# A change to a kernel

A Trainium2 kernel in raw Bass for eight cores. Each change is traced through the code before it is run; then its result is given, and at the end why.

## The inputs

From the reference program:

~~~python
D_MODEL = 1024
BATCH = 4
SEQ = 8192
DEPTH = 1
D_MIX = D_MODEL
D_CONV = D_MIX // 2
CONV_GROUPS = 8
CONV_GROUP_DIM = D_CONV // CONV_GROUPS
CONV_K_MIX = 3
DN_HEADS = 4
DN_HEAD_DIM = (D_MIX - D_CONV) // DN_HEADS
DN_QK = DN_HEADS * DN_HEAD_DIM
DN_V = DN_HEADS * DN_HEAD_DIM
CONV_K_QKV = 4
CHUNK = 64
FFN_HIDDEN = ((8 * D_MODEL // 3 + 255) // 256) * 256
N_MOD = 6
EPS = 1e-6
P_IN = 3 * D_CONV + 2 * DN_QK + 2 * DN_V + 2 * DN_HEADS
def setup_inputs(seed: int = 0) -> dict:
    key = jax.random.key(seed)
    ks = jax.random.split(key, 20)
    f32 = jnp.float32
    L, D = DEPTH, D_MODEL
    def normal(k, shape, scale):
        return jax.random.normal(k, shape, f32) * scale
    dt = jnp.exp(jax.random.uniform(ks[12], (L, DN_HEADS), f32) * (math.log(0.1) - math.log(0.001)) + math.log(0.001))
    return {
        'x': normal(ks[0], (BATCH, SEQ, D), 1.0),
        'c': normal(ks[1], (BATCH, D), 1.0),
        'w_ada': normal(ks[2], (L, D, N_MOD * D), 0.5 * D ** -0.5),
        'b_ada': normal(ks[3], (L, N_MOD * D), 0.02),
        'w_ada_final': normal(ks[4], (D, 2 * D), 0.5 * D ** -0.5),
        'b_ada_final': normal(ks[5], (2 * D,), 0.02),
        'g_norm_mix': 1.0 + normal(ks[6], (L, D), 0.1),
        'g_norm_ffn': 1.0 + normal(ks[7], (L, D), 0.1),
        'g_norm_final': 1.0 + normal(ks[8], (D,), 0.1),
        'w_in': normal(ks[9], (L, D, P_IN), D ** -0.5),
        'conv_w_mix': normal(ks[10], (L, CONV_K_MIX, D_CONV), CONV_K_MIX ** -0.5),
        'conv_w_qkv': normal(ks[11], (L, CONV_K_QKV, 2 * DN_QK + DN_V), CONV_K_QKV ** -0.5),
        'a_log': jnp.log(jax.random.uniform(ks[13], (L, DN_HEADS), f32, minval=1.0, maxval=16.0)),
        'dt_bias': dt + jnp.log(-jnp.expm1(-dt)),
        'g_conv_out': 1.0 + normal(ks[14], (L, D_CONV), 0.1),
        'g_dn_out': 1.0 + normal(ks[15], (L, DN_HEAD_DIM), 0.1),
        'w_out': normal(ks[16], (L, D_MIX, D), D_MIX ** -0.5),
        'w_gate_up': normal(ks[17], (L, D, 2 * FFN_HIDDEN), D ** -0.5),
        'w_down': normal(ks[18], (L, FFN_HIDDEN, D), FFN_HIDDEN ** -0.5),
    }
~~~

## The kernel

This version passes the check below. Parts that the changes do not touch are left out, as marked.

~~~python
import numpy as np
from contextlib import ExitStack
import concourse.bass as bass
import concourse.mybir as mybir
from concourse.bass_utils import run_bass_kernel_spmd
F32 = mybir.dt.float32
BF = mybir.dt.bfloat16
AF = mybir.ActivationFunctionType
ALU = mybir.AluOpType
AX = mybir.AxisListType
P = 128
D = 1024
TB = 512
# ... lines 14 to 27 left out
    def tick(self, *key, by=1):
        self.n += by
        self.now[key] = self.n
        return self.sem, by
    def dma(self, *key):
        return self.tick(*key, by=16)
    def at(self, *key):
        return self.sem, (1 if self.known is None else self.known[key])
# ... lines 36 to 46 left out
    at = [((i + 0.5) / len(a), n, i) for n, a in enumerate(lists) for i in range(len(a))]
    return [lists[n][i] for _, n, i in sorted(at)]
def emit(nblk_own, nblk_pre, known, counts):
    nc = bass.Bass("TRN2", target_bir_lowering=False)
    NTOK_OWN = nblk_own * TB
    NTOK_PRE = nblk_pre * TB
# ... lines 53 to 88 left out
    with ExitStack() as es:
        evs = []
        def ev(name):
            e = Ev(nc, es, name, known)
            evs.append(e)
            return e
# ... lines 95 to 113 left out
        cwq = sb("cwq", [P, 12, 4])
# ... lines 115 to 132 left out
        h1T = sb("h1T", [P, 8, TB], BF)
        modbc = sb("modbc", [P, 2, D])
        sh_o, gs_o = modbc[:, 0, :], modbc[:, 1, :]
        arena = sb("arena", [P, 28992])
# ... lines 137 to 149 left out
        qkvp = carve(3120, BF, 12)
# ... lines 151 to 159 left out
        kT, ktok, v, M = ([carve(1024, BF), s1[:, 1024 * i:1024 * i + 1024].bitcast(BF).rearrange("p (a b) -> p a b", a=4)]
                          for i in range(4))
        qT, W, T, Q, attn = (carve(1024, BF) for _ in range(5))
        Ef = carve(1024, F32, 2)
# ... lines 164 to 174 left out
        def set_of(b):
            return 0 if b >= nblk_pre else (nblk_pre - b) % 2
        def c4(tile, c):
            return tile[:, c, :].rearrange("p (a b) -> p a b", a=4)
        def full(b):
            return b >= nblk_pre
        ada_jobs = [(w_ada_d, 0, "pp", 0), (w_ada_d, 1, "pp", 1), (w_ada_d, 2, "gate", 0), (w_ada_d, 5, "gate", 1),
                    (w_ada_d, 3, "pp", 2), (w_ada_d, 4, "pp", 3), (w_adaf_d, 0, "mod", 0), (w_adaf_d, 1, "mod", 1)]
        NADA = 16
        NFOLD = 30
        NCAST = 48
        nad = min(nblk_pre - 1, 6)
        ncb = nblk_pre - 1
        f0 = min(2, nblk_pre - 1)
        nfb = nblk_pre - f0
        ada_of = [list(range(4 + 12 * b // nad, 4 + 12 * (b + 1) // nad)) if b < nad else [] for b in range(nblk_pre)]
        cast_of = [list(range(NCAST * b // ncb, NCAST * (b + 1) // ncb)) if b < ncb else [] for b in range(nblk_pre)]
        fold_of = [list(range(NFOLD * (b - f0) // nfb, NFOLD * (b - f0 + 1) // nfb + (b == LP))) if b >= f0 else []
                   for b in range(nblk_pre)]
        const_in, cmb_in, sel_in, wab_in, kw_in, vw_in = (
            ev(n) for n in ("const_in", "cmb_in", "sel_in", "wab_in", "kw_in", "vw_in"))
        stA_in, stB_in, brow_in, gfin_in = (ev(n) for n in ("stA_in", "stB_in", "brow_in", "gfin_in"))
        fold_in = [ev("fold0_in"), ev("fold1_in")]
        fold_out = [ev("fold0_out"), ev("fold1_out")]
        cast_a, cast_g = ev("cast_a"), ev("cast_g")
        xin_in = [ev("xin%d_in" % i) for i in range(4)]
        x_out = [ev("x%d_out" % i) for i in range(NT)]
        ring_in = [ev("ring%d_in" % i) for i in range(NSLOT)]
        setup_dve, setup_pool, setup_act, crep_dve, fold_pool, bc_mm, bc_dve = (
            ev(n) for n in ("setup_dve", "setup_pool", "setup_act", "crep_dve", "fold_pool", "bc_mm", "bc_dve"))
        ssx_act, rx_pool, xs_dve, xT_mm, hT_act, hT_dve = (
            ev(n) for n in ("ssx_act", "rx_pool", "xs_dve", "xT_mm", "hT_act", "hT_dve"))
# ... lines 207 to 212 stand in the diff
        Q0_dve, y_mm, t_mm, q_mm, W_dve, T_dve, Q_act, Qf_dve = (
            ev(n) for n in ("Q0_dve", "y_mm", "t_mm", "q_mm", "W_dve", "T_dve", "Q_act", "Qf_dve"))
        m_out, m_in, lane_dve, lane_out, T_in, T0_pool = (
            ev(n) for n in ("m_out", "m_in", "lane_dve", "lane_out", "T_in", "T0_pool"))
        p_mm, R_dve, v_mm, vs_dve, vn_act, ds_mm, Sd_pool, S_dve, Sb_act = (
            ev(n) for n in ("p_mm", "R_dve", "v_mm", "vs_dve", "vn_act", "ds_mm", "Sd_pool", "S_dve", "Sb_act"))
        o_mm, osq_act, os_dve, or_pool, on_dve, ot_mm, ot_act = (
            ev(n) for n in ("o_mm", "osq_act", "os_dve", "or_pool", "on_dve", "ot_mm", "ot_act"))
        h_mm, h_act, c_mm, u_dve, uh_pool, cm_mm, cm_act, gb_mm, ya_dve, ysq_act, ys_dve, yr_pool, yn_pool = (
            ev(n) for n in ("h_mm", "h_act", "c_mm", "u_dve", "uh_pool", "cm_mm", "cm_act", "gb_mm", "ya_dve", "ysq_act",
                            "ys_dve", "yr_pool", "yn_pool"))
        z_mm, z_act, op_mm, x1_dve = (ev(n) for n in ("z_mm", "z_act", "op_mm", "x1_dve"))
        fg_mm, fu_mm, fs_act, fa_dve, fd_mm, x2_dve = (
            ev(n) for n in ("fg_mm", "fu_mm", "fs_act", "fa_dve", "fd_mm", "x2_dve"))
        fin_act, fr_pool, fin_dve, fin_pool = (ev(n) for n in ("fin_act", "fr_pool", "fin_dve", "fin_pool"))
        def win_src(g):
            return win_bf[:, g * 512:(g + 1) * 512].rearrange("(k p) c -> p k c", p=P), 8, 512
        def wgu_src(g, up):
            wd = min(512, HID - g * 512)
            c0 = (HID if up else 0) + g * 512
            return wgu_bf[:, c0:c0 + wd].rearrange("(k p) c -> p k c", p=P), 8, wd
        def wdn_src(hf, G):
            n = min(8, NHC - G * 8)
            r0 = G * 8 * P
            return wdn_bf[r0:r0 + n * P, hf * 512:(hf + 1) * 512].rearrange("(k p) c -> p k c", p=P), n, 512
        plan = []
        slot_of = {}
        def load(key, src, cast, last):
# ... lines 241 to 281 left out
        def chunk_steps(b, skew):
            seq = [("base", b)] + [(s, b, lvl) for lvl in range(4, 7) for s in ("merge_y", "merge_t")]
            seq += [("st_p", b), ("st_v", b)] + ([("st_o", b)] if full(b) else []) + [("st_s", b)]
# ... lines 285 to 293 left out
        def prep_steps(b):
            out = [("conv_k", b, 1, h) for h in range(4)]
            out += [("conv_v", b, c) for c in range(NT)]
            if full(b):
# ... lines 298 to 301 left out
            for c in range(NT):
                dec += [("decay", b, c)]
                if full(b):
# ... lines 305 to 317 left out
        def proj_kv(b):
            out = [("halo_in", b)] + [("proj", b, 1, h) for h in range(4)] + [("proj", b, 2, h) for h in range(4)] + [("ab", b)]
            if full(b) or b == LP:
                out += [("proj", b, 0, h) for h in range(4)]
            return out + [("halo_out", b)]
        def proj_rest(b):
            out = [("z_gate", b, c) for c in range(NT)] if full(b) else []
# ... lines 325 to 327 left out
            if full(b):
# ... lines 329 to 334 left out
        def order():
# ... lines 336 to 340 left out
            for b in range(NB):
                nxt_n, nxt_T = norm_steps(b + 1, 0) if b + 1 < NB else ([], [])
                prep, dec = prep_steps(b)
                if not full(b):
# ... lines 345 to 380 left out
        def col4(b, c, at):
            return scx[set_of(b)][:, at + 4 * c:at + 4 * c + 4]
# ... lines 383 to 386 left out
        def psk(key):
            return ps[bank_of[key]]
        def pbk(key):
            return psb[bank_of[key]]
        def pe_program(pe):
# ... lines 392 to 427 left out
            def project(t, wt, j, hT, c0=0):
                n = TB - c0
                for kc in range(8):
                    mm = pe.matmul(t[:, 0:n], lhsT=wt[:, kc, j * P:(j + 1) * P], rhs=hT[:, kc, c0:TB], start=(kc == 0),
                                   stop=(kc == 7))
                return mm
            def project_tok(t, wt, c):
                for kc in range(8):
                    mm = pe.matmul(t[:], lhsT=h1T[:, kc, c * P:(c + 1) * P], rhs=wt[:, kc, :], start=(kc == 0), stop=(kc == 7))
                return mm
            def proj(b, t, h):
                if h == 0:
                    if full(b) or t == 0:
                        pe.wait_ge(*rin(("pj", b, t)))
                    elif b == 0:
                        pe.wait_ge(*(kw_in if t == 1 else vw_in).at())
                    if t == 1:
                        wait_hT(b, 0)
                wt = rtile(("pj", b, t)) if full(b) or t == 0 else ring[t - 1]
                bank = take("d", ("pj", b, t, h), (pj_act if h % 2 == 0 else pj_dve).at(b, t, h))
                project(bank, wt, h, h1T, 0 if full(b) or t else TB - P).then_inc(*pj_mm.tick(b, t, h))
            def ab(b):
                t = take("d", ("ab", b), scd.at(b, "xb"))
                if b == 0:
                    pe.wait_ge(*wab_in.at())
                for tt in range(NT):
                    for kc in range(8):
                        mm = pe.matmul(t[:, tt * 8:(tt + 1) * 8], lhsT=h1T[:, kc, tt * P:(tt + 1) * P], rhs=wab[:, kc, :],
# ... lines 456 to 461 stand in the diff
                    pe.wait_ge(*setup_dve.at("diag"))
                    pe.wait_ge(*halo_pool.at(b, "in"))
                    pe.wait_ge(*pj_act.at(b, t, 2))
                    pe.wait_ge(*pj_dve.at(b, t, 3))
                cc = t * 4 + h
                for tap in range(4):
                    mm = pe.matmul(bank[:], lhsT=diagq[:, cc, tap, :], rhs=qkvp[:, cc, 5 + tap:5 + tap + TB],
                                   start=(tap == 0), stop=(tap == 3))
                mm.then_inc(*ck_mm.tick(b, t, h))
# ... lines 471 to 476 stand in the diff
                    for tap in range(4):
                        mm = pe.matmul(hs(bank, h), lhsT=qkvp[:, 8 + h, 5 + tap + c * P:5 + tap + (c + 1) * P],
                                       rhs=diagq[:, 8 + h, tap, :], start=(tap == 0), stop=(tap == 3))
                mm.then_inc(*cv_mm.tick(b, c))
            def sumsq(b):
                kt_, qt_ = M[set_of(b)], attn
                bank = take("n", ("ss", b), scd.at(b, "qe") if full(b) else sca.at(b, "lk"))
                pe.wait_ge(*ksq_dve.at(b, 1, 3))
                for t in ((1, 0) if full(b) else (1,)):
                    if t == 0:
                        pe.wait_ge(*ksq_dve.at(b, 0, 3))
                    for c in range(NT):
                        for h in range(4):
                            k_ = (1 - t) * 16 + c * 4 + h
                            mm = pe.matmul(bank[:, k_:k_ + 1], lhsT=(kt_ if t else qt_)[:, h, c * P:(c + 1) * P],
                                           rhs=onesb[:, 0:1], start=True, stop=True)
                mm.then_inc(*ss_mm.tick(b))
            def k_tok(b, c):
                take("n", ("kt", b, c), kt_act.at(b, c))
                for h in range(4):
                    pe.wait_ge(*ck_act.at(b, 1, h))
                    mm = pe.transpose(out=pbk(("kt", b, c))[:, h * P:(h + 1) * P], in_=kT[set_of(b)][:, h, c * P:(c + 1) * P],
                                      identity=identb[:])
                mm.then_inc(*kt_mm.tick(b, c))
            def scal1(b):
                t = take("n", ("gc", b), scd.at(b, "gl"))
                pe.wait_ge(*scd.at(b, "g"))
                pe.matmul(t[:, 0:16], lhsT=Uf, rhs=sc[:, CG], start=True, stop=True)
                pe.matmul(t[:, 16:32], lhsT=onesf, rhs=sc[:, CG], start=True, stop=True).then_inc(*gc_mm.tick(b))
            def rows(b):
                take("n", ("rows", b), rows_dve.at(b))
                pe.wait_ge(*scd.at(b, "split"))
                for i in range(3 if full(b) else 2):
# ... lines 510 to 512 left out
            def decay(b, c):
# ... lines 514 to 521 left out
                for h in range(4):
                    kc_ = kT[set_of(b)][:, h, c * P:(c + 1) * P]
                    mm = pe.matmul(hs(t, h), lhsT=kc_, rhs=kc_, start=True, stop=True)
                mm.then_inc(*g_mm.tick(b, c))
            def attn_(b, c):
# ... lines 527 to 536 left out
                t = take("n", ("a", b, c), attn_dve.at(b, c))
                for h in range(4):
                    pe.wait_ge(*ck_act.at(b, 0, h))
                    mm = pe.matmul(hs(t, h), lhsT=kT[set_of(b)][:, h, c * P:(c + 1) * P], rhs=qT[:, h, c * P:(c + 1) * P],
                                   start=True, stop=True)
                mm.then_inc(*a_mm.tick(b, c))
            def merge_y(b, c, lvl):
# ... lines 544 to 546 left out
                for h in range(4):
                    mm = pe.matmul(hs(t, h), lhsT=c4(M[set_of(b)], c)[:, h, :], rhs=c4(T, c)[:, h, :], start=False, stop=h == 3)
# ... lines 549 to 572 left out
            def st_p(b, c):
                t = take("n", ("p", b, c), R_dve.at(b, c))
                pe.wait_ge(*state_before(b, c))
                for h in range(4):
                    mm = pe.matmul(hs(t, h), lhsT=kT[set_of(b)][:, h, c * P:(c + 1) * P], rhs=Sbf[:, h, :],
                                   start=True, stop=True)
                mm.then_inc(*p_mm.tick(b, c))
            def st_v(b, c):
                t = take("n", ("v", b, c), vn_act.at(b, c) if full(b) else vs_dve.at(b, c))
                pe.wait_ge(*R_dve.at(b, c))
                pe.wait_ge(*Qf_dve.at(b, c))
                for h in range(4):
                    mm = pe.matmul(hs(t, h), lhsT=c4(Q, c)[:, h, :], rhs=c4(v[set_of(b)], c)[:, h, :], start=True, stop=True)
                mm.then_inc(*v_mm.tick(b, c))
            def st_o(b, c):
# ... lines 588 to 590 left out
                for h in range(4):
                    pe.matmul(hs(t, h), lhsT=qT[:, h, c * P:(c + 1) * P], rhs=Sbf[:, h, :], start=True, stop=False)
                    mm = pe.matmul(hs(t, h), lhsT=c4(attn, c)[:, h, :], rhs=c4(vnew, c % 2)[:, h, :], start=False, stop=True)
                mm.then_inc(*o_mm.tick(b, c))
            def st_s(b, c):
# ... lines 596 to 598 left out
                for h in range(4):
                    mm = pe.matmul(hs(t, h), lhsT=c4(ktok[set_of(b)], c)[:, h, :], rhs=c4(vnews, c % 2)[:, h, :],
                                   start=True, stop=True)
                mm.then_inc(*ds_mm.tick(b, c))
            def proj_h(b, j):
# ... lines 604 to 606 left out
                project(t, rtile(("h", b)), j, h1T, 0 if full(b) else TB - P).then_inc(*h_mm.tick(b, j))
            def proj_c(b, j):
# ... lines 609 to 611 left out
                project(t, rtile(("c", b)), j, h1T, 0 if full(b) else TB - P).then_inc(*c_mm.tick(b, j))
            def conv_m(b, c):
# ... lines 614 to 617 left out
                for j in range(4):
                    for tap in range(3):
                        mm = pe.matmul(hs(t, j), lhsT=ucv[:, j, 6 + tap + c * P:6 + tap + (c + 1) * P], rhs=diagm[:, j, tap, :],
                                       start=(tap == 0), stop=(tap == 2))
# ... lines 622 to 663 left out
            def ffn_down(b, hf, G):
# ... lines 665 to 667 left out
                for tt in range(NT):
                    if G == 0:
                        take("d", ("fd", b, hf, tt), x2_dve.at(b, hf, tt))
                    for j in range(n):
                        J = G * 8 + j
                        mm = pe.matmul(psk(("fd", b, hf, tt))[:], lhsT=actT[:, J, tt * P:(tt + 1) * P],
# ... lines 674 to 683 left out
        def sync_program(sp):
# ... lines 685 to 703 left out
            def setup():
                for out, in_ in ((cst[:], cst_d), (cTs[:], cT_d), (prm[:, c_negA:c_negA + 4], alog_d),
                                 (prm[:, c_dtb:c_dtb + 4], dtb_d), (prm[:, c_pm:c_pm + 1], pmask_d),
                                 (prm[:, c_gmix:c_gmix + 8], gmix_d), (bpp[:], bpp_d), (gpp[:], gpp_d), (cwm[:], cwm_d),
                                 (cwq[:], cwq_d)):
# ... lines 709 to 755 left out
            def decay(b, c):
# ... lines 757 to 759 left out
                sp.dma_start(out=M_dr[b % 2][:, c * 512:(c + 1) * 512], in_=M[set_of(b)][:, c, :]).then_inc(*m_out.dma(b, c))
            def lane_in(b):
                sp.wait_ge(*m_out.at(b, 3))
                if b:
                    sp.wait_ge(*lane_dve.at(b - 1, 8, 1))
# ... lines 765 to 769 left out
            def lane_store(b):
                sp.wait_ge(*lane_dve.at(b, "out"))
# ... lines 772 to 781 left out
            def proj(b, t, h):
                if h == 0 and (full(b) or t == 0):
# ... lines 784 to 813 left out
        def pool_program(pool):
# ... lines 815 to 818 left out
            def setup():
# ... lines 820 to 832 left out
                pool.memset(qkvp[:, :, 0:8], 0.0).then_inc(*halo_pool.tick(0, "in"))
                pool.wait_ge(*const_in.at())
                for cc in range(4, 12):
                    for j in range(4):
                        if (cc + j) % 2:
                            pool.tensor_scalar(out=diagq[:, cc, j, :], in0=identf, scalar1=cwq[:, cc, j:j + 1], scalar2=0.0,
                                               op0=ALU.mult, op1=ALU.add)
                pool.memset(halo[:], 0.0).then_inc(*setup_pool.tick("diag"))
            def mod_pp(g):
                if g == 0:
                    for cc in range(4):
                        for j in range(4):
                            pool.tensor_scalar(out=diagq[:, cc, j, :], in0=identf, scalar1=cwq[:, cc, j:j + 1], scalar2=0.0,
                                               op0=ALU.mult, op1=ALU.add)
                    for jj in range(4):
                        for j in range(3):
                            op = pool.tensor_scalar(out=diagm[:, jj, j, :], in0=identf, scalar1=cwm[:, jj, j:j + 1],
                                                    scalar2=0.0, op0=ALU.mult, op1=ALU.add)
# ... lines 851 to 861 left out
                    return
                src = stB[:, (i % 2) * 1024:(i % 2) * 1024 + 1024]
                pool.wait_ge(*fold_in[i % 2].at(i))
                if i == 0:
                    pool.wait_ge(*bc_dve.at(5))
                if i == 8:
                    pool.wait_ge(*bc_dve.at(7))
                if i < 8:
                    pool.tensor_scalar(out=src, in0=src, scalar1=prm[:, c_gmix + i:c_gmix + i + 1], scalar2=None, op0=ALU.mult
                                       ).then_inc(*fold_pool.tick(i, "g"))
                    pool.wait_ge(*fold_pool.at(i, "g"))
                if i > 1:
                    pool.wait_ge(*fold_out[i % 2].at(i - 2))
                pool.tensor_tensor(out=stB[:, 2048 + (i % 2) * 512:2560 + (i % 2) * 512].bitcast(BF), in0=src,
                                   in1=gates[:, 0 if i < 8 else 1, :], op=ALU.mult).then_inc(*fold_pool.tick(i))
            def norm(b, f, tt):
                pool.wait_ge(*ssx_act.at(b, f, tt))
                r = st[:, f, 4 + tt:5 + tt]
                before = norm_before(b, f)
                if before:
                    pool.wait_ge(*xs_dve.at(*before, tt))
                pool.tensor_scalar(out=r, in0=st[:, f, tt:tt + 1], scalar1=1.0 / D, scalar2=EPS, op0=ALU.mult, op1=ALU.add
                                   ).then_inc(*rx_pool.tick(b, f, tt, 0))
                pool.wait_ge(*rx_pool.at(b, f, tt, 0))
                if b == 0 and tt == 0:
                    pool.wait_ge(*setup_pool.at("half"))
                root(r, 1, rx_pool.tick(b, f, tt))
# ... lines 889 to 895 stand in the diff
                pool.wait_ge(*halo_pool.at(b - 1, "out"))
                pool.tensor_copy(out=qkvp[:, c0:12, 5:8], in_=halo[:, c0:12, 0:3]).then_inc(*halo_pool.tick(b, "in"))
                if full(b):
                    if b > nblk_pre:
                        pool.wait_ge(*cm_mm.at(b - 1, 3))
                    pool.wait_ge(*uh_pool.at(b - 1, "out"))
                    pool.tensor_copy(out=ucv[:, :, 6:8], in_=uhalo[:]).then_inc(*uh_pool.tick(b, "in"))
            def halo_out(b):
                pool.wait_ge(*pj_act.at(b, 2, 2))
                pool.wait_ge(*pj_dve.at(b, 2, 3))
                c0 = 4
                if full(b) or b == LP:
                    pool.wait_ge(*pj_act.at(b, 0, 2))
                    pool.wait_ge(*pj_dve.at(b, 0, 3))
                    c0 = 0
                pool.wait_ge(*halo_pool.at(b, "in"))
                if b == 0:
                    pool.wait_ge(*setup_pool.at("diag"))
                if b == LP:
                    pool.tensor_scalar(out=halo[:, c0:12, 0:3], in0=qkvp[:, c0:12, TB + 5:TB + 8],
                                       scalar1=prm[:, c_pm:c_pm + 1], scalar2=None, op0=ALU.mult
                                       ).then_inc(*halo_pool.tick(b, "out"))
                else:
                    pool.tensor_copy(out=halo[:, c0:12, 0:3], in_=qkvp[:, c0:12, TB + 5:TB + 8]
                                     ).then_inc(*halo_pool.tick(b, "out"))
            def u_halo(b):
                pool.wait_ge(*u_dve.at(b, 3))
                if b == LP:
                    pool.tensor_scalar(out=uhalo[:], in0=ucv[:, :, TB + 6:TB + 8], scalar1=prm[:, c_pm:c_pm + 1],
                                       scalar2=None, op0=ALU.mult).then_inc(*uh_pool.tick(b, "out"))
                else:
                    pool.wait_ge(*uh_pool.at(b, "in"))
                    pool.tensor_copy(out=uhalo[:], in_=ucv[:, :, TB + 6:TB + 8]).then_inc(*uh_pool.tick(b, "out"))
            def gate_b(b, c):
                r = st[:, 3, c * 8:c * 8 + 8]
                pool.wait_ge(*ys_dve.at(b, c))
                pool.tensor_scalar(out=r, in0=r, scalar1=1.0 / 64, scalar2=EPS, op0=ALU.mult, op1=ALU.add
# ... lines 933 to 954 left out
            def o_norm(b, c):
# ... lines 956 to 962 left out
                pool.tensor_tensor(out=r, in0=r, in1=st[:, 5, c * 4:c * 4 + 4], op=ALU.add).then_inc(*or_pool.tick(b, c, 1))
                pool.wait_ge(*or_pool.at(b, c, 1))
                root(r, 4, or_pool.tick(b, c))
            def final(b, tt):
# ... lines 967 to 970 left out
                pool.tensor_scalar(out=r, in0=st[:, 2, tt:tt + 1], scalar1=1.0 / D, scalar2=EPS, op0=ALU.mult, op1=ALU.add
# ... lines 972 to 975 left out
                pool.tensor_tensor(out=X[:, tt, :], in0=X[:, tt, :], in1=sh_o, op=ALU.add).then_inc(*fin_pool.tick(b, tt))
# ... lines 977 to 982 left out
        def dve_program(dve):
            def setup():
# ... lines 985 to 996 left out
                for cc in range(4, 12):
                    for j in range(4):
                        if (cc + j) % 2 == 0:
                            op = dve.tensor_scalar(out=diagq[:, cc, j, :], in0=identf, scalar1=cwq[:, cc, j:j + 1], scalar2=0.0,
                                                   op0=ALU.mult, op1=ALU.add)
                op.then_inc(*setup_dve.tick("diag"))
            def ada(jid):
                _, _, kind, i = ada_jobs[jid // 2]
                half = jid % 2
                t = psk(("ada", jid))
                dve.wait_ge(*bc_mm.at(jid))
                if kind == "pp":
# ... lines 1009 to 1012 left out
                    dve.tensor_reduce(out=ppr[:, i, half * 4:half * 4 + 4], in_=tmp, axis=AX.X, op=ALU.add
# ... lines 1014 to 1017 left out
                dve.tensor_tensor(out=row, in0=t[:], in1=row, op=ALU.add).then_inc(*bc_dve.tick(jid))
                if kind == "mod" and i == 1:
                    dve.wait_ge(*bc_dve.at(jid))
                    dve.wait_ge(*gfin_in.at())
                    dve.scalar_tensor_tensor(out=row, in0=row, scalar=1.0, in1=stB[:, 3072 + half * 512:3584 + half * 512],
                                             op0=ALU.add, op1=ALU.mult).then_inc(*bc_dve.tick("gs"))
            def mod_pp(g):
                dve.wait_ge(*bc_dve.at("red", 11 if g else 3))
                dve.tensor_tensor(out=ppr[:, 2 * g:2 * g + 2, :], in0=ppr[:, 2 * g:2 * g + 2, :], in1=bpp[:, 2 * g:2 * g + 2, :],
                                  op=ALU.add).then_inc(*bc_dve.tick("sum", g))
                dve.wait_ge(*bc_dve.at("sum", g))
                cg, ch = ((c_gsm, c_shm), (c_gsf, c_shf))[g]
                dve.scalar_tensor_tensor(out=prm[:, cg:cg + 8], in0=ppr[:, 2 * g + 1, :], scalar=1.0, in1=gpp[:, g, :],
                                         op0=ALU.add, op1=ALU.mult)
# ... lines 1032 to 1037 left out
            def norm_T(b, f, kp):
# ... lines 1039 to 1042 left out
                dve.wait_ge(*xT_mm.at(b, f, kp))
                if kp == 1:
                    dve.wait_ge(*bc_dve.at("pp", f))
                for k2 in range(2):
                    kc = kp * 2 + k2
                    op = dve.tensor_scalar(out=hT[:, kc, :], in0=pbk(("xT", b, f, kp))[:, k2 * 512:(k2 + 1) * 512],
                                           scalar1=prm[:, cg + kc:cg + kc + 1], scalar2=prm[:, ch + kc:ch + kc + 1],
                                           op0=ALU.mult, op1=ALU.add)
                op.then_inc(*hT_dve.tick(b, f, kp))
            def proj(b, t, h):
                if h % 2 == 0:
                    return
                dve.wait_ge(*pj_mm.at(b, t, h))
                if b:
                    dve.wait_ge(*halo_pool.at(b - 1, "out"))
                c0 = 0 if full(b) or t else TB - P
                dve.tensor_copy(out=qkvp[:, t * 4 + h, 8 + c0:8 + TB], in_=psk(("pj", b, t, h))[:, 0:TB - c0]
                                ).then_inc(*pj_dve.tick(b, t, h))
            def ab(b):
                t = psk(("ab", b))[:, 0:32].rearrange("p (a b) -> p a b", a=4)
                dve.wait_ge(*ab_mm.at(b))
                if b:
                    dve.wait_ge(*scd.at(b - 1, "sp"))
                    dve.wait_ge(*sca.at(b - 1, "abs"))
                dve.tensor_tensor(out=sc[:, 0:16].rearrange("p (a b) -> p a b", a=4), in0=t[:, :, 0:4],
                                  in1=bch(prm[:, c_dtb:c_dtb + 4]), op=ALU.add)
                dve.tensor_scalar(out=sc[:, 16:32].rearrange("p (a b) -> p a b", a=4), in0=t[:, :, 4:8], scalar1=-1.0,
                                  scalar2=None, op0=ALU.mult).then_inc(*scd.tick(b, "xb"))
# ... lines 1071 to 1076 stand in the diff
                        dve.wait_ge(*y_mm.at(b - 1, 3, 6))
                    elif b > 1:
                        dve.wait_ge(*y_mm.at(b - 2, 3, 6))
# ... lines 1080 to 1085 stand in the diff
                    if b > nblk_pre:
                        dve.wait_ge(*or_pool.at(b - 1, 3, 1))
                    dve.tensor_scalar(out=st[:, 5, 0:16], in0=psk(("ss", b))[:, 16:32], scalar1=P * EPS,
                                      scalar2=P * EPS * EPS, op0=ALU.mult, op1=ALU.add).then_inc(*scd.tick(b, "qe"))
            def scal0(b):
                dve.wait_ge(*sca.at(b, "l"))
                if b:
                    dve.wait_ge(*scd.at(b - 1, "aM"))
                dve.scalar_tensor_tensor(out=sc[:, SPL], in0=sc[:, X32], scalar=0.0, in1=sc[:, XL], op0=ALU.max, op1=ALU.add
                                         ).then_inc(*scd.tick(b, "sp"))
                dve.wait_ge(*scd.at(b, "sp"))
                if b:
                    dve.wait_ge(*gc_mm.at(b - 1))
                else:
                    dve.wait_ge(*setup_dve.at("negA"))
                dve.tensor_tensor(out=sc[:, CG].rearrange("p (a b) -> p a b", a=4),
                                  in0=sc[:, 160:176].rearrange("p (a b) -> p a b", a=4),
                                  in1=bch(prm[:, c_negA:c_negA + 4]), op=ALU.mult).then_inc(*scd.tick(b, "g"))
            def scal1(b):
                dve.wait_ge(*gc_mm.at(b))
                if b:
                    dve.wait_ge(*scd.at(b - 1, "V"))
                dve.tensor_copy(out=sc[:, GCL], in_=psk(("gc", b))[:, 0:32]).then_inc(*scd.tick(b, "gl"))
            def scal2(b):
                gc, gl, lk = sc[:, 192:208], sc[:, 208:224], sc[:, LK]
                ex, V, R1 = sc[:, EXI], sc[:, CV], sc[:, CR]
                n = 48 if full(b) else 32
                dve.wait_ge(*scd.at(b, "gl"))
# ... lines 1114 to 1117 left out
                dve.scalar_tensor_tensor(out=ex[:, 0:16], in0=lk, scalar=-0.5, in1=gc, op0=ALU.mult, op1=ALU.add)
# ... lines 1119 to 1121 left out
                dve.scalar_tensor_tensor(out=V[:, 16:32], in0=gc, scalar=-2.0, in1=ex[:, 0:16], op0=ALU.mult, op1=ALU.add
                                         ).then_inc(*scd.tick(b, "b"))
                dve.tensor_tensor(out=V[:, 0:16], in0=ex[:, 0:16], in1=ex[:, 16:32], op=ALU.add).then_inc(*scd.tick(b, "aM"))
                if full(b):
                    dve.tensor_copy(out=V[:, 32:48], in_=gc)
                dve.wait_ge(*scd.at(b, "b"))
                dve.tensor_tensor(out=ex[:, 32:48], in0=V[:, 16:32], in1=gl, op=ALU.add).then_inc(*scd.tick(b, "V"))
# ... lines 1129 to 1145 left out
                x_ = scx[set_of(b)]
                dve.tensor_scalar(out=x_[:, 64:96], in0=x_[:, 0:32], scalar1=-1.0, scalar2=None, op0=ALU.mult
                                  ).then_inc(*scd.tick(b, "neg"))
            def rows(b):
                n = 48 if full(b) else 32
# ... lines 1151 to 1154 left out
            def decay(b, c):
                i = 0 if full(b) else c % 2
                dve.wait_ge(*g_mm.at(b, c))
                dve.wait_ge(*ef_act.at(b, c, 0))
                dve.tensor_tensor(out=M[set_of(b)][:, c, :], in0=psk(("g", b, c))[:], in1=Ef[:, i, :], op=ALU.mult
                                  ).then_inc(*M_dve.tick(b, c))
            def attn_(b, c):
                dve.wait_ge(*a_mm.at(b, c))
                dve.wait_ge(*ef_act.at(b, c, 1))
                dve.tensor_tensor(out=attn[:, c, :], in0=psk(("a", b, c))[:], in1=Ef[:, 1, :], op=ALU.mult
                                  ).then_inc(*attn_dve.tick(b, c))
                qc = qT[:, :, c * P:(c + 1) * P]
                dve.tensor_tensor(out=qc, in0=qc, in1=Erow, op=ALU.mult).then_inc(*qd_dve.tick(b, c))
            def lane(b, i):
                pr, y = Ef[:, 0, :], Ef[:, 1, 0:64]
                def at(t, off, *dims):
                    return bass.AP(t.tensor, t.offset + off, [list(t.ap[0])] + [list(d) for d in dims])
                if i == 0:
# ... lines 1173 to 1175 left out
                    if full(b):
                        dve.wait_ge(*attn_dve.at(b, 3))
                    dve.tensor_copy(out=at(lane_Z[:], 16, [34, 8]), in_=at(lane_M[:], 1, [34, 8])
                                    ).then_inc(*lane_dve.tick(b, 1, 4))
                    dve.wait_ge(*lane_dve.at(b, 1, 4))
                if i == 0:
# ... lines 1182 to 1185 left out
                    op.then_inc(*lane_dve.tick(b, 2, 1))
                    dve.wait_ge(*lane_dve.at(b, 2, 1))
                    dve.tensor_tensor(out=y[:, 0:16], in0=pr[:, 0:16], in1=pr[:, 16:32], op=ALU.add).then_inc(*lane_dve.tick(b, 2, 2))
                    dve.wait_ge(*lane_dve.at(b, 2, 2))
# ... lines 1190 to 1193 left out
                    op.then_inc(*lane_dve.tick(b, 2, 3))
                    dve.wait_ge(*lane_dve.at(b, 2, 3))
                    dve.tensor_tensor(out=at(lane_Z[:], 32, [68, 4], [16, 2], [1, 2]), in0=at(pr, 0, [4, 4], [2, 2], [1, 2]),
                                      in1=at(pr, 16, [4, 4], [2, 2], [1, 2]), op=ALU.add).then_inc(*lane_dve.tick(b, 2, 4))
                    dve.wait_ge(*lane_dve.at(b, 2, 4))
                if i in (1, 2):
# ... lines 1200 to 1205 left out
                    op.then_inc(*lane_dve.tick(b, n, 1))
                    dve.wait_ge(*lane_dve.at(b, n, 1))
                    dve.tensor_reduce(out=y[:, 0:8 * n], in_=pr.rearrange("p (x k) -> p x k", k=n)[:, 0:8 * n, :], axis=AX.X,
                                      op=ALU.add).then_inc(*lane_dve.tick(b, n, 2))
                    dve.wait_ge(*lane_dve.at(b, n, 2))
# ... lines 1211 to 1214 left out
                    op.then_inc(*lane_dve.tick(b, n, 3))
                    dve.wait_ge(*lane_dve.at(b, n, 3))
                    for p_ in range(m):
                        op = dve.tensor_reduce(out=at(lane_Z[:], p_ * 34 * n + 16 * n, [16, n], [1, n]),
                                               in_=at(pr, p_ * n ** 3, [n * n, n], [n, n], [1, n]), axis=AX.X, op=ALU.add)
                    op.then_inc(*lane_dve.tick(b, n, 4))
                    dve.wait_ge(*lane_dve.at(b, n, 4))
                if i == 3:
                    if b:
                        dve.wait_ge(*lane_out.at(b - 1))
                    dve.tensor_copy(out=lane_T[:], in_=lane_Z[:]).then_inc(*lane_dve.tick(b, "out"))
# ... lines 1226 to 1236 left out
            def merge_t(b, c, lvl):
                if lvl < 6:
                    dve.wait_ge(*t_mm.at(b, c, lvl))
                    dve.tensor_copy(out=T[:, c, :], in_=psk(("t", b, c, lvl))[:]).then_inc(*T_dve.tick(b, c, lvl))
# ... lines 1241 to 1245 left out
            def st_p(b, c):
                dve.wait_ge(*p_mm.at(b, c))
                dve.wait_ge(*v_act.at(b, c))
                vc = c4(v[set_of(b)], c)
                for h in range(4):
                    op = dve.scalar_tensor_tensor(out=vc[:, h, :], in0=hs(psk(("p", b, c)), h),
                                                  scalar=col4(b, c, NS1_)[:, h:h + 1], in1=vc[:, h, :], op0=ALU.mult, op1=ALU.add)
# ... lines 1253 to 1257 left out
            def st_s(b, c):
# ... lines 1259 to 1264 left out
                dve.tensor_tensor(out=S32, in0=Sd, in1=ps3(("s", b, c)), op=ALU.add).then_inc(*S_dve.tick(b, c))
# ... lines 1266 to 1269 left out
            def o_norm(b, c):
# ... lines 1271 to 1273 left out
                dve.tensor_reduce(out=st[:, 4, c * 4:c * 4 + 4], in_=osq, axis=AX.X, op=ALU.add).then_inc(*os_dve.tick(b, c))
                dve.wait_ge(*or_pool.at(b, c))
                dve.wait_ge(*z_act.at(b, c))
                for h in range(4):
                    op = dve.scalar_tensor_tensor(out=c4(zs, c)[:, h, :], in0=hs(psk(("o", b, c)), h),
# ... lines 1279 to 1281 left out
            def proj_c(b, j):
                dve.wait_ge(*c_mm.at(b, j))
                dve.wait_ge(*h_act.at(b, j))
                c0 = 0 if full(b) else TB - P
                h_ = hcb[:, j % 2, :] if full(b) else Erow[:, j, :]
                if b > nblk_pre:
                    dve.wait_ge(*uh_pool.at(b - 1, "out"))
                dve.tensor_tensor(out=ucv[:, j, 8 + c0:8 + TB], in0=psk(("c", b, j))[:, 0:TB - c0], in1=h_, op=ALU.mult
                                  ).then_inc(*u_dve.tick(b, j))
            def gate_b(b, c):
# ... lines 1292 to 1296 left out
                dve.tensor_tensor(out=ya[:, c % 2, :], in0=psk(("gb", b, c))[:], in1=cvt[:, c % 2, :], op=ALU.mult
# ... lines 1298 to 1301 left out
                dve.tensor_reduce(out=st[:, 3, c * 8:c * 8 + 8], in_=cvt[:, c % 2, :].rearrange("p (a b) -> p a b", a=8), axis=AX.X,
                                  op=ALU.add).then_inc(*ys_dve.tick(b, c))
            def out_proj(b, tt):
# ... lines 1305 to 1307 left out
                for hf in range(2):
                    cols = slice(hf * 512, (hf + 1) * 512)
                    dve.wait_ge(*op_mm.at(b, tt, hf))
                    dve.tensor_tensor(out=X[:, tt, cols], in0=psk(("op", b, tt, hf))[:], in1=xtile(1, tt)[:, cols], op=ALU.add
                                      ).then_inc(*x1_dve.tick(b, tt, hf))
            def ffn_up(b, J):
                dve.wait_ge(*fu_mm.at(b, J))
                dve.wait_ge(*fs_act.at(b, J))
                dve.tensor_tensor(out=actT[:, J, :], in0=psk(("fu", b, J))[:], in1=sl[:, J % 2, :], op=ALU.mult
                                  ).then_inc(*fa_dve.tick(b, J))
            def ffn_down(b, hf, G):
# ... lines 1319 to 1321 left out
                for tt in range(NT):
                    dve.wait_ge(*fd_mm.at(b, hf, G, tt))
                    dve.wait_ge(*x1_dve.at(b, tt, hf))
                    dve.tensor_tensor(out=X[:, tt, cols], in0=psk(("fd", b, hf, tt))[:], in1=X[:, tt, cols], op=ALU.add
# ... lines 1326 to 1340 left out
        def act_program(act):
# ... lines 1342 to 1357 left out
                if before:
                    act.wait_ge(*xT_mm.at(*before, 3))
                    act.wait_ge(*rx_pool.at(*before, tt))
                if f and b > nblk_pre:
                    act.wait_ge(*fin_act.at(b - 1, tt))
                act.activation(out=xsb[:, tt, :], in_=src, func=AF.Square, accum_out=st[:, f, tt:tt + 1]
                               ).then_inc(*ssx_act.tick(b, f, tt))
            def norm_T(b, f, kp):
                if kp % 2:
                    return
                cg, ch = ((c_gsm, c_shm), (c_gsf, c_shf))[f]
                hT = h2T if f else h1T
                act.wait_ge(*xT_mm.at(b, f, kp))
                if kp == 0:
                    act.wait_ge(*bc_dve.at("pp", f))
                for k2 in range(2):
                    kc = kp * 2 + k2
                    op = act.activation(out=hT[:, kc, :], in_=pbk(("xT", b, f, kp))[:, k2 * 512:(k2 + 1) * 512], func=AF.Identity,
                                        scale=prm[:, cg + kc:cg + kc + 1], bias=prm[:, ch + kc:ch + kc + 1])
                op.then_inc(*hT_act.tick(b, f, kp))
            def proj(b, t, h):
                if h % 2:
                    return
                act.wait_ge(*pj_mm.at(b, t, h))
                if b:
                    act.wait_ge(*halo_pool.at(b - 1, "out"))
                c0 = 0 if full(b) or t else TB - P
# ... lines 1385 to 1392 stand in the diff
                act.activation(out=v[set_of(b)][:, c, :], in_=psk(("cv", b, c))[:], func=AF.Silu).then_inc(*v_act.tick(b, c))
            def k_tok(b, c):
                act.wait_ge(*kt_mm.at(b, c))
                act.activation(out=ktok[set_of(b)][:, c, :], in_=pbk(("kt", b, c))[:, 0:512], func=AF.Copy
                               ).then_inc(*kt_act.tick(b, c))
            def scal0(b):
                act.wait_ge(*scd.at(b, "xb"))
                if b:
                    act.wait_ge(*scd.at(b - 1, "sp"))
                act.activation(out=sc[:, XABS], in_=sc[:, X32], func=AF.Abs).then_inc(*sca.tick(b, "abs"))
                act.wait_ge(*sca.at(b, "abs"))
                act.activation(out=sc[:, XE], in_=sc[:, XABS], func=AF.Exp, scale=-1.0).then_inc(*sca.tick(b, "e"))
                act.wait_ge(*sca.at(b, "e"))
                act.activation(out=sc[:, XL], in_=sc[:, XE], func=AF.Ln, bias=1.0).then_inc(*sca.tick(b, "l"))
            def sumsq(b):
                act.wait_ge(*ss_mm.at(b))
                if b:
                    act.wait_ge(*scd.at(b - 1, "V"))
                act.activation(out=sc[:, LK], in_=psk(("ss", b))[:, 0:16], func=AF.Ln, bias=EPS).then_inc(*sca.tick(b, "lk"))
            def scal2(b):
                act.wait_ge(*scd.at(b, "V"))
                if b > 1:
                    act.wait_ge(*scd.at(b - 2, "neg"))
                act.activation(out=scx[set_of(b)][:, 0:64], in_=sc[:, EXI], func=AF.Exp).then_inc(*sca.tick(b, "ex"))
            def decay(b, c):
                i = 0 if full(b) else c % 2
                act.wait_ge(*em_mm.at(b, c))
                k_ = c - 1 if full(b) else c - 2
                if k_ >= 0:
# ... lines 1422 to 1428 stand in the diff
                act.wait_ge(*er_mm.at(b, c))
                if c:
                    act.wait_ge(*qd_dve.at(b, c - 1))
                elif b > nblk_pre:
                    act.wait_ge(*os_dve.at(b - 1, 3))
                act.activation(out=flat(Erow), in_=psk(("er", b, c))[:], func=AF.Exp).then_inc(*er_act.tick(b, c))
                act.wait_ge(*ea_mm.at(b, c))
                if c:
                    act.wait_ge(*attn_dve.at(b, c - 1))
                act.activation(out=Ef[:, 1, :], in_=psk(("ea", b, c))[:], func=AF.Exp).then_inc(*ef_act.tick(b, c, 1))
            def merge_t(b, c, lvl):
                if lvl < 6:
                    act.wait_ge(*q_mm.at(b, c, lvl))
                    act.activation(out=Q[:, c, :], in_=psk(("q", b, c, lvl))[:], func=AF.Copy).then_inc(*Q_act.tick(b, c, lvl))
            def st_v(b, c):
                if full(b):
                    act.wait_ge(*vs_dve.at(b, c))
                    act.activation(out=vnew[:, c % 2, :], in_=psk(("v", b, c))[:], func=AF.Copy).then_inc(*vn_act.tick(b, c))
            def st_s(b, c):
                act.wait_ge(*S_dve.at(b, c))
                act.activation(out=Sbf, in_=S32, func=AF.Copy).then_inc(*Sb_act.tick(b, c))
                if b == LP and c == 3:
                    act.wait_ge(*S_dve.at("masked"))
                    act.activation(out=Sbf, in_=S32, func=AF.Copy).then_inc(*Sb_act.tick("masked"))
            def o_norm(b, c):
                act.wait_ge(*o_mm.at(b, c))
                act.wait_ge(*(os_dve.at(b, c - 1) if c else qd_dve.at(b, 3)))
                act.activation(out=flat(osq), in_=psk(("o", b, c))[:], func=AF.Square).then_inc(*osq_act.tick(b, c))
            def proj_h(b, j):
                act.wait_ge(*h_mm.at(b, j))
                if full(b):
                    if j > 1:
                        act.wait_ge(*u_dve.at(b, j - 2))
                    act.activation(out=hcb[:, j % 2, :], in_=psk(("h", b, j))[:], func=AF.Copy).then_inc(*h_act.tick(b, j))
                else:
                    if j == 0:
                        act.wait_ge(*bc_dve.at("red", 11))
                    act.activation(out=Erow[:, j, :], in_=psk(("h", b, j))[:, 0:P], func=AF.Copy).then_inc(*h_act.tick(b, j))
            def conv_m(b, c):
# ... lines 1468 to 1472 left out
                act.activation(out=cvt[:, c % 2, :], in_=psk(("cm", b, c))[:], func=AF.Copy).then_inc(*cm_act.tick(b, c))
# ... lines 1474 to 1476 left out
            def z_gate(b, c):
                act.wait_ge(*z_mm.at(b, c))
                act.activation(out=zs[:, c, :], in_=psk(("z", b, c))[:], func=AF.Silu).then_inc(*z_act.tick(b, c))
# ... lines 1480 to 1483 left out
            def ffn_up(b, J):
# ... lines 1485 to 1490 left out
                act.activation(out=sl[:, J % 2, :], in_=psk(("fg", b, J))[:], func=AF.Silu).then_inc(*fs_act.tick(b, J))
# ... lines 1492 to 1537 left out
def make_in_maps(inp, nblk_own=8, nblk_pre=8):
# ... lines 1539 to 1553 left out
    cwq = f(inp['conv_w_qkv'][0])
    cw_qkv = np.ascontiguousarray(cwq.T.reshape(12, 128, 4).transpose(1, 0, 2))
# ... lines 1556 to 1565 left out
    n_own = nblk_own * TB
    n_pre = nblk_pre * TB
# ... lines 1568 to 1570 left out
    for core in range(8):
# ... lines 1572 to 1577 left out
        m["pmask"] = np.full((P, 1), float(half), np.float32)
# ... lines 1579 to 1582 left out
def kernel(**inputs):
# ... lines 1584 to 1588 left out
    B, S_, _ = inputs['x'].shape
    out = np.empty((B, S_, D), np.float32)
    halfS = S_ // 2
    for core in range(8):
# ... lines 1593 to 1595 left out
~~~

## The check

Each version is built for the chip and then run in the instruction-level simulator with its race detector on. The run must end, and the outputs must be finite and agree with the reference within bounds. A version can fail by a data race, a semaphore race, a deadlock, NaN or inf, wrong values, a read of memory that it has not written, or a refusal by the build. The simulator fills memory that was never written with NaN and refuses most reads of bytes that still belong to an earlier tile.

## Change 1, to the kernel above

~~~diff
--- before.py
+++ after.py
@@ -207,6 +207,7 @@
         pj_mm, pj_act, pj_dve, halo_pool = (ev(n) for n in ("pj_mm", "pj_act", "pj_dve", "halo_pool"))
         ab_mm, ck_mm, ck_act, ksq_dve, ss_mm, cv_mm, v_act, kt_mm, kt_act = (
             ev(n) for n in ("ab_mm", "ck_mm", "ck_act", "ksq_dve", "ss_mm", "cv_mm", "v_act", "kt_mm", "kt_act"))
+        ck_dve = ev("ck_dve")
         sca, scd, gc_mm, rows_mm, rows_dve = (ev(n) for n in ("sc_act", "sc_dve", "gc_mm", "rows_mm", "rows_dve"))
         em_mm, ef_act, g_mm, M_dve, er_mm, er_act, ea_mm, a_mm, attn_dve, qd_dve = (
             ev(n) for n in ("em_mm", "ef_act", "g_mm", "M_dve", "er_mm", "er_act", "ea_mm", "a_mm", "attn_dve", "qd_dve"))
@@ -456,6 +457,8 @@
                                        start=(kc == 0), stop=(kc == 7))
                 mm.then_inc(*ab_mm.tick(b))
             def conv_k(b, t, h):
+                if full(b):
+                    return
                 bank = take("n", ("ck", b, t, h), ck_act.at(b, t, h))
                 if h == 0:
                     pe.wait_ge(*setup_pool.at("diag"))
@@ -471,6 +474,7 @@
             def conv_v(b, c):
                 bank = take("n", ("cv", b, c), v_act.at(b, c))
                 if c == 0:
+                    pe.wait_ge(*halo_pool.at(b, "in"))
                     pe.wait_ge(*pj_act.at(b, 2, 2))
                     pe.wait_ge(*pj_dve.at(b, 2, 3))
                 for h in range(4):
@@ -889,7 +893,9 @@
             def halo_in(b):
                 if b == 0:
                     return
-                pool.wait_ge(*(ck_mm.at(b - 1, 0, 3) if full(b - 1) else cv_mm.at(b - 1, 3)))
+                if full(b - 1):
+                    pool.wait_ge(*ck_dve.at(b - 1, 0, 3, 3))
+                pool.wait_ge(*cv_mm.at(b - 1, 3))
                 if b - 2 >= nblk_pre:
                     pool.wait_ge(*fd_mm.at(b - 2, 1, 2, 3))
                 c0 = 0 if full(b) else 4
@@ -1071,6 +1077,7 @@
             def conv_k(b, t, h):
                 src = (kT[set_of(b)] if t else qT)[:, h, :]
                 dst = (M[set_of(b)] if t else attn)[:, h, :]
+                conv_taps(b, t, h)
                 dve.wait_ge(*ck_act.at(b, t, h))
                 if t and h == 0 and b:
                     if full(b) and b > nblk_pre:
@@ -1080,6 +1087,26 @@
                 if t == 0 and h == 0 and b > nblk_pre:
                     dve.wait_ge(*o_mm.at(b - 1, 3))
                 dve.tensor_tensor(out=dst, in0=src, in1=src, op=ALU.mult).then_inc(*ksq_dve.tick(b, t, h))
+            def conv_taps(b, t, h):
+                if not full(b):
+                    return
+                cc, acc = t * 4 + h, Ef[:, h % 2, :]
+                if h == 0:
+                    dve.wait_ge(*halo_pool.at(b, "in"))
+                    dve.wait_ge(*pj_act.at(b, t, 2))
+                    dve.wait_ge(*pj_dve.at(b, t, 3))
+                if t == 1 and h < 2:
+                    if b > nblk_pre:
+                        dve.wait_ge(*attn_dve.at(b - 1, 3))
+                    dve.wait_ge(*lane_dve.at(b - 1, "out"))
+                else:
+                    dve.wait_ge(*(ck_act.at(b, t, h - 2) if h > 1 else ck_act.at(b, 1, h + 2)))
+                dve.tensor_scalar(out=acc, in0=qkvp[:, cc, 5:5 + TB], scalar1=cwq[:, cc, 0:1], scalar2=None, op0=ALU.mult
+                                  ).then_inc(*ck_dve.tick(b, t, h, 0))
+                for tap in range(1, 4):
+                    dve.wait_ge(*ck_dve.at(b, t, h, tap - 1))
+                    dve.scalar_tensor_tensor(out=acc, in0=qkvp[:, cc, 5 + tap:5 + tap + TB], scalar=cwq[:, cc, tap:tap + 1],
+                                             in1=acc, op0=ALU.mult, op1=ALU.add).then_inc(*ck_dve.tick(b, t, h, tap))
             def sumsq(b):
                 if full(b):
                     dve.wait_ge(*sca.at(b, "lk"))
@@ -1385,8 +1412,9 @@
                 act.activation(out=qkvp[:, t * 4 + h, 8 + c0:8 + TB], in_=psk(("pj", b, t, h))[:, 0:TB - c0], func=AF.Copy
                                ).then_inc(*pj_act.tick(b, t, h))
             def conv_k(b, t, h):
-                act.wait_ge(*ck_mm.at(b, t, h))
-                act.activation(out=(kT[set_of(b)] if t else qT)[:, h, :], in_=psk(("ck", b, t, h))[:], func=AF.Silu
+                act.wait_ge(*(ck_dve.at(b, t, h, 3) if full(b) else ck_mm.at(b, t, h)))
+                act.activation(out=(kT[set_of(b)] if t else qT)[:, h, :], in_=Ef[:, h % 2, :] if full(b) else psk(("ck", b, t, h))[:],
+                               func=AF.Silu
                                ).then_inc(*ck_act.tick(b, t, h))
             def conv_v(b, c):
                 act.wait_ge(*cv_mm.at(b, c))
@@ -1422,7 +1450,9 @@
                     act.wait_ge(*M_dve.at(b, k_))
                 elif full(b) and b > nblk_pre:
                     act.wait_ge(*M_dve.at(b - 1, 3))
-                if b and c < (1 if full(b) else 2):
+                if full(b) and c == 0:
+                    act.wait_ge(*ck_act.at(b, 0, 3))
+                if b and not full(b) and c < 2:
                     act.wait_ge(*lane_dve.at(b - 1, "out"))
                 act.activation(out=Ef[:, i, :], in_=psk(("em", b, c))[:], func=AF.Exp).then_inc(*ef_act.tick(b, c, 0))
             def attn_(b, c):
~~~

### Trace

1. Hunks in order.
- New event `ck_dve`, so one more semaphore.
- PE `conv_k` returns at once for full blocks: its PSUM take and its waits go.
- PE `conv_v` gains a wait on `halo_pool.at(b, "in")`.
- Pool `halo_in` waits for `ck_dve.at(b - 1, 0, 3, 3)` after a full block, and always for `cv_mm.at(b - 1, 3)`.
- DVE `conv_k` calls the new `conv_taps`, which builds the four-tap sum in `Ef[:, h % 2, :]` from `qkvp` and `cwq`.
- ACT `conv_k` reads `Ef` instead of PSUM for full blocks.
- ACT `decay` waits for `ck_act.at(b, 0, 3)` at full c = 0; the wait on `lane_dve` "out" remains for pre blocks.

2. Operands and arithmetic. `Ef` is `carve(1024, F32, 2)`, two slots of 512 floats; `acc` is one slot, and the source is 512 bf16 columns at 5 + tap, ending at column 520 for tap 3. The old form multiplied by `diagq[:, cc, tap, :]`, built as `identf` times `cwq[:, cc, j]`. The new one multiplies by `cwq[:, cc, tap:tap + 1]` with cc = t*4 + h, so tap and channel agree: cc 0 to 3 for q, 4 to 7 for k. Both tensors of `scalar_tensor_tensor` are in SBUF from partition 0, with a [P,1] scalar read at its own dtype. The in-place form has `in1` and `out` identical, not partially overlapping. `cwq` is its own `sb` tensor, and DVE `setup` already read it for `diagq`. These operands are legal.

3. Are the taps ordered among themselves? The Trainium skill (VectorE) warns that the DRAIN does not make a same-engine read-after-write safe. Tap 0 increments `ck_dve(b,t,h,0)`; taps 1, 2 and 3 each wait for `tap - 1`. ACT waits for tap 3. Each (t,h) adds 4, so a block adds 32, all from DVE in queue order. No other engine increments it. Closed.

4. Slot reuse by hand, first full block.
- t=1, h=0 uses slot 0 and h=1 slot 1, after `lane_dve.at(b - 1, "out")`.
- h=2 waits for `ck_act(b,1,0)`, h=3 for `ck_act(b,1,1)`.
- t=0, h=0 waits for `ck_act(b,1,2)`, h=1 for `ck_act(b,1,3)`; h=2 and 3 wait for `ck_act(b,0,0)` and `(b,0,1)`.

Every `ck_act` wait names the previous reader of that slot. The names fit k before q, and `prep_steps` starts with `("conv_k", b, 1, h)`. The q entries themselves are in omitted lines.

5. Who else uses `Ef`? ACT `decay` and `attn_` write it; DVE `decay` and `attn_` read it; `lane` uses `pr = Ef[:, 0, :]` and `y = Ef[:, 1, 0:64]`. Lane "out" is the copy after the last matrix stage, and earlier stages each end with a waited tick. For later full blocks `attn_dve.at(b - 1, 3)` covers slot 1 too. For the first full block, pre decay of b-1 feeds M to the lane, so "out" follows it. In the other direction, ACT writes slot 0 at `decay(b,0)` after `ck_act(b,0,3)`, and slot 1 in `attn_` later in the same queue. `ck_act(b,0,3)` implies every earlier tick of ACT's conv reads and all taps. Closed by that wait.

6. Can that ACT wait name a later ACT instruction? Full `sumsq` on PE waits for `ksq_dve.at(b, 0, 3)`, which follows `ck_act(b,0,3)`. `sumsq` feeds LK, then V and the decay scalars. The decay therefore already depended on that conversion. No new cycle.

7. Do `qkvp` writes wait for DVE's new reads? ACT `proj` waits for `pj_mm` and the old halo, formerly sufficient because PE read the convolution input in queue order. Now ACT's own `conv_k(b-1,t,h)` waits for `ck_dve(b-1,t,h,3)` before its later `proj(b)` writes. DVE's odd-h writes follow `conv_k`, which waited for `ck_act`, hence for tap 3. Pool waits for the last q tap and for `cv_mm(b-1,3)`. The first read at each t waits for `halo_pool(b,"in")`, `pj_act(b,t,2)` and `pj_dve(b,t,3)`, covering all four heads. Closed.

8. What did the old `ck_mm` also protect? It ordered ACT's write of `kT` behind earlier PE reads. Is that lost? DVE has passed `g_mm`, `a_mm` and `p_mm` of the previous block, if that is a full one, in `decay`, `attn_` and `st_p` before issuing these taps (at the first full block `set_of` makes block b-2 the last user of that `kT`), and ACT has passed `kt_mm`. The tap tick then carries those waits to ACT.

For `qT` the readers are `attn_` and `st_o`. DVE waits for `a_mm` in `attn_`; ACT waits for `o_mm` in `o_norm`. The explicit DVE `o_mm.at(b - 1, 3)` in `conv_k` comes after the first q taps, so it alone would be too late for head 0. The protection is that `o_norm(b-1,3)` precedes `conv_k(b,0,0)` in ACT's queue. That placement is in omitted lines, though `o_norm` feeds block b-1's output projection. M and `attn` writes keep their waits on `y_mm` and `o_mm`, since those sit before `ksq_dve`.

9. PE's removed waits. `conv_v` regains the halo wait and still waits for the t=2 projections; `diagq` 8 to 11 was guarded in block 0's `conv_k`, which still runs. `k_tok`, `attn_` and `sumsq` wait for `ck_act` or `ksq_dve`. Skipping a take removes both its occupant and its release, and the remaining takes carry their own release events. The ACT conditional does not evaluate `psk(("ck",...))` for a full block. Pre blocks are unchanged.

10. Is `lane_dve.at(b - 1, "out")` always earlier in DVE's queue than the taps? For b > `nblk_pre`, the old `conv_k` already waits for `y_mm.at(b - 1, 3, 6)`, and the merge needs the lane's result. For b = `nblk_pre`, the old wait is only `y_mm.at(b - 2, 3, 6)`. If `lane(LP,3)` stood after `conv_k(nblk_pre,1,0)`, DVE would wait for its own later instruction and hang. The deciding lines of `order()` are left out. Nothing printed puts the lane there.

11. Forecast. No certain fault follows from the printed lines. The riskiest new access is the tap-0 write of `Ef` in the first full block, closed for data by `lane_dve.at(b - 1, "out")`; its queue position leaves a possible deadlock. A less likely second risk is `qT` against `st_o`. The aliases, slot turns and lost PE ordering otherwise close through ACT and DVE waits, so passing is the more likely result.

Verdict before the run: it passes the check (chance of passing: 70 in 100).

### Result

The version passed the check. It also gave the right result on a Trainium2 chip.

## Why change 1 passed

A near version failed with a data race:

~~~text
RaceCondition: Single-core race (core 0)
READ(arena) without proper synchronization with prior op WRITE(arena) which is Pool instruction #292, but this READ is only synchronized with Pool instructions through #291.
Prior Instruction I-22190 :  PL TensorCopy out=[dt.bfloat16@arena_set+16389:[[57984, 128], [520, 12], [1, 3]]] in=[dt.bfloat16@halo_set:[[48, 128], [4, 12], [1, 3]]]  update:S[s_halo_pool]++1
Current Instruction I-5468 :  PE Matmult out=[dt.float32@ps5_set:[[512, 128], [1, 128]]] in=[dt.bfloat16@diagq_set+4096:[[6144, 128], [1, 128]], dt.bfloat16@arena_set+20549:[[57984, 128], [1, 128]]] start_tensor_calc=True stop_tensor_calc=False tile_size=(128, 128) tile_position=(0, 0) 
~~~

From that version to this one:

~~~diff
--- before.py
+++ after.py
@@ -475,4 +475,5 @@
                 bank = take("n", ("cv", b, c), v_act.at(b, c))
                 if c == 0:
+                    pe.wait_ge(*halo_pool.at(b, "in"))
                     pe.wait_ge(*pj_act.at(b, 2, 2))
                     pe.wait_ge(*pj_dve.at(b, 2, 3))
~~~

The place that the near version breaks is PE's `conv_v` in a full block. It reads `qkvp` columns 5 to 7, which Pool's `halo_in` writes. Before the change, PE met `pe.wait_ge(*halo_pool.at(b, "in"))` in `conv_k`, ahead of `conv_v` on the same queue. Change 1 makes `conv_k` return at once for full blocks, so that wait goes too. The waits on `pj_act` and `pj_dve` do not replace it: projections wait for the previous block's halo "out", not for this block's "in".

The near version differs only by the wait in `conv_v`. Its message shows Pool's TensorCopy at arena +16389, 12 rows of pitch 520, columns 5 to 7. PE reads at +20549, which is 8 x 520 + 5 past the base 16384: cc 8, tap 0. The weight `diagq+4096` is 8 x 4 x 128, again cc 8, tap 0. So the pair is the halo copy and `conv_v`'s first matmul. "only synchronized with Pool instructions through #291" means that the copy, #292, is the one uncovered.

The deciding rule is from the code and the message: a wait removed with a block must be restored, or its order given in another way, for every later reader that relied on it.

The trace in hindsight. The forecast was right. Step 9 decided it: "`conv_v` regains the halo wait" is the line whose absence gives the near version's race. Step 11 named the `Ef` write as riskiest, while the near run shows the `conv_v` halo read failing. Step 9's "Pre blocks are unchanged" is not exact: `conv_v`'s new wait runs in pre blocks too, where PE has already met it in `conv_k`, so it orders nothing new there. 

Steps 7, 8 and 10 rested partly on the left-out `order()`: ACT's `conv_k(b-1)` before `proj(b)`, `o_norm(b-1,3)` before `conv_k(b,0,0)`, and, on DVE, the lane and, after a full block, the previous block's `st_p` before the taps. Step 9's remark on bank takes also rested on left-out lines. The pass settles for the checker step 10's doubt about a deadlock and the `qT` doubt of step 8. The chip gave the right result too.

To carry over. When a block of PE work is skipped on some iterations, list the waits inside it and check which later reads on that queue relied on them, as `conv_v` relied on `conv_k`'s wait for the halo copy.
